# A change to a kernel

A Trainium2 kernel in raw Bass. Each change is traced through the code before it is run; then its result is given, and at the end why.

## The inputs

From the reference program:

~~~python
D_MODEL = 1024
BATCH = 1
SEQ = 2048
DEPTH = 1
DEC_BATCH = 8
DEC_SEQ = 4
PAST_LEN = 2048
PAGE_SIZE = 128
PLE_DIM = 256
N_HEADS_SB = 8
HEAD_DIM_SB = 64
D_SB = N_HEADS_SB * HEAD_DIM_SB
N_GROUPS_MLP = 8
GROUP_DIM_MLP = 64
D_MLP = N_GROUPS_MLP * GROUP_DIM_MLP
D_MIX = D_SB + D_MLP
D_IN = 3 * D_SB + 2 * D_MLP
CHUNK = 128
Q_BLOCK = 128
D_FF = 2816
CONV_W = 3
EPS = 1e-6
SB_BIAS_INIT = -7.0
kernel_name = "hymba_stickbreak_chunkmlp_convffn_ple_step"
_drawn_inputs = setup_inputs
def setup_inputs(seed: int = 0) -> dict:
    key = jax.random.key(seed)
    ks = jax.random.split(key, 28)
    f32 = jnp.float32
    nrm = lambda k, shape, scale: jax.random.normal(k, shape, f32) * scale
    n_pages = PAST_LEN // PAGE_SIZE
    n_used = DEC_BATCH * n_pages
    n_phys = n_used + n_used // 4
    page_table = jax.random.permutation(ks[0], n_phys)[:n_used].reshape(DEC_BATCH, n_pages).astype(jnp.int32)
    return {
        "x_prompt": nrm(ks[1], (BATCH, SEQ, D_MODEL), 1.0),
        "x_sample": nrm(ks[2], (DEC_BATCH, DEC_SEQ, D_MODEL), 1.0),
        "cache_k": nrm(ks[3], (DEPTH, n_phys, PAGE_SIZE, N_HEADS_SB, HEAD_DIM_SB), 1.0),
        "cache_v": nrm(ks[4], (DEPTH, n_phys, PAGE_SIZE, N_HEADS_SB, HEAD_DIM_SB), 1.0),
        "state_conv": nrm(ks[5], (DEPTH, DEC_BATCH, CONV_W - 1, D_FF), 1.0),
        "page_table": page_table,
        "p_prompt": nrm(ks[6], (DEPTH, BATCH, SEQ, PLE_DIM), 1.0),
        "p_sample": nrm(ks[7], (DEPTH, DEC_BATCH, DEC_SEQ, PLE_DIM), 1.0),
        "norm_mix_g": 1.0 + nrm(ks[8], (DEPTH, D_MODEL), 0.1),
        "w_in": nrm(ks[9], (DEPTH, D_MODEL, D_IN), D_MODEL ** -0.5),
        "sb_bias": SB_BIAS_INIT + nrm(ks[24], (DEPTH, N_HEADS_SB), 0.5),
        "gn_sb": 1.0 + nrm(ks[10], (DEPTH, D_SB), 0.1),
        "gn_mlp": 1.0 + nrm(ks[11], (DEPTH, D_MLP), 0.1),
        "w_spatial": nrm(ks[12], (DEPTH, N_GROUPS_MLP, CHUNK, CHUNK), CHUNK ** -0.5),
        "b_spatial": 1.0 + nrm(ks[13], (DEPTH, N_GROUPS_MLP, CHUNK), 0.1),
        "w_out": nrm(ks[14], (DEPTH, D_MIX, D_MODEL), D_MIX ** -0.5),
        "norm_ffn_g": 1.0 + nrm(ks[15], (DEPTH, D_MODEL), 0.1),
        "w_up": nrm(ks[16], (DEPTH, D_MODEL, 2 * D_FF), D_MODEL ** -0.5),
        "conv_w": nrm(ks[17], (DEPTH, CONV_W, D_FF), CONV_W ** -0.5),
        "conv_b": nrm(ks[18], (DEPTH, D_FF), 0.02),
        "w_down": nrm(ks[19], (DEPTH, D_FF, D_MODEL), D_FF ** -0.5),
        "norm_ple_g": 1.0 + nrm(ks[20], (DEPTH, D_MODEL), 0.1),
        "w_ple_gate": nrm(ks[21], (DEPTH, D_MODEL, D_MODEL), D_MODEL ** -0.5),
        "w_ple_proj": nrm(ks[22], (DEPTH, PLE_DIM, D_MODEL), PLE_DIM ** -0.5),
        "final_norm_g": 1.0 + nrm(ks[23], (D_MODEL,), 0.1),
    }
def setup_inputs(seed=0):
    import zlib
    import numpy as np
    out = dict(_drawn_inputs(seed))
    spreads = {}
    factors = {'conv_b': 7.062, 'norm_ple_g': 4.627}
    for name, (base, spread) in spreads.items():
        noise = np.random.default_rng([zlib.crc32(name.encode()), seed]).standard_normal(out[name].shape)
        drawn = base * np.exp(spread * noise) if base else spread * noise
        out[name] = __import__('jax').numpy.asarray(drawn.astype(out[name].dtype))
    for name, factor in factors.items():
        out[name] = (out[name] * factor).astype(out[name].dtype)
    return out
~~~

## The kernel

This version passes the check below. Parts that the changes do not touch are left out, as marked.

~~~python
from contextlib import ExitStack
import concourse.bass as bass
from concourse import mybir
F32 = mybir.dt.float32
F32R = mybir.dt.float32r
I32 = mybir.dt.int32
ALU = mybir.AluOpType
ACT = mybir.ActivationFunctionType
AX = mybir.AxisListType
P = 128
BANK = 512
EPS = 1e-6
CHUNK_COLS = 512
class Alloc:
    def __init__(self, nc, ctx, phase):
        self.nc, self.ctx, self.phase, self.sems = nc, ctx, phase, []
    def sb(self, name, shape, dt=F32):
        return self.ctx.enter_context(self.nc.sbuf_tensor(f"{self.phase}_{name}", shape, dt))
    def bank(self, name, shape=(P, BANK)):
        return self.ctx.enter_context(self.nc.psum_tensor(f"{self.phase}_{name}", list(shape), F32))
    def sem(self, name):
        self.sems.append(self.nc.alloc_semaphore(name=f"{self.phase}_{name}"))
        return self.sems[-1]
    def free_sems(self):
        with self.nc.Block() as block:
            @block.gpsimd
            def _(pool):
                self.nc.clear_and_free_semaphores(self.sems)
def f32(ap):
    return ap.bitcast(F32)
def wait_apart(eng, sem, value):
    eng.wait_ge(sem, 1)
    eng.wait_ge(sem, value)
def split_product(nc, out, stat_hi, stat_lo, mov_hi, mov_lo, first, last):
# ... lines 35 to 41 stand in the diff
        ps = m.bank("ps")
        made, loaded, turned, copied = m.sem("made"), m.sem("loaded"), m.sem("turned"), m.sem("copied")
        with nc.Block() as block:
            @block.sync
            def _(sp):
                at = 0
                for name in ("norm_mix_g", "gn_sb", "gn_mlp", "norm_ffn_g", "norm_ple_g", "final_norm_g", "conv_w", "conv_b"):
                    v = T[name]
                    v = v if name == "final_norm_g" else v[0]
                    v = v.rearrange("j (k p) -> (j k) p", p=P) if name == "conv_w" else v.rearrange("(k p) -> k p", p=P)
                    n = v.shape[0]
                    sp.dma_start(rows[at:at + n, :], v).then_inc(loaded, 16)
                    at += n
                assert at == P
# ... lines 56 to 61 stand in the diff
                pool.wait_ge(made, 1)
                nc.gpsimd.affine_select(out=keep["ident"][:, :], in_=keep["ident"][:, :], pattern=[[-1, P]],
                                        compare_op=ALU.is_equal, fill=0.0, base=0, channel_multiplier=1).then_inc(made, 1)
                nc.gpsimd.memset(keep["mean1024"][:, :], 1.0 / 1024)
                nc.gpsimd.memset(keep["mean512"][:, :], 1.0 / 512)
                nc.gpsimd.memset(keep["eps"][:, :], EPS)
            @block.tensor
            def _(pe):
                pe.wait_ge(loaded, 16 * 10)
                pe.wait_ge(made, 2)
                nc.tensor.transpose(ps[:, 0:P], rows[:, :], keep["ident"][:, :]).then_inc(turned, 1)
            @block.vector
            def _(dve):
                dve.wait_ge(turned, 1)
                nc.vector.tensor_copy(keep["cols"][:, :], ps[:, 0:P]).then_inc(copied, 1)
G_MIX, G_OUT, G_FFN, G_PLE, G_FIN, CONV_W0, CONV_B0 = 0, 8, 16, 24, 32, 40, 106
def project_mlp(nc, keep, T, D):
    NT = 17
    with ExitStack() as ctx:
# ... lines 81 to 83 left out
        w_raw = [m.sb(f"w_raw{n}", [P, 4, BANK]) for n in range(2)]
        x_raw = [m.sb(f"x_raw{n}", [P, 1024]) for n in range(2)]
        p_raw = [m.sb(f"p_raw{n}", [P, 256]) for n in range(2)]
# ... lines 87 to 95 left out
        ws = m.sb("ws", [P, 8, P])
        wsT = m.sb("wsT", [P, 8, P])
        wsT32 = m.sb("wsT32", [32, 8, 32])
        bs_raw = m.sb("bs_raw", [8, P])
# ... lines 100 to 108 left out
        ps_acc = [m.bank(f"ps_acc{n}") for n in range(2)]
        ps_x = m.bank("ps_x", (P, 2 * BANK))
        ps_p = m.bank("ps_p")
        ps_o = m.bank("ps_o")
        ps_mix = m.bank("ps_mix")
        ps_junk = m.bank("ps_junk")
        w_loaded = [m.sem(f"w_loaded{n}") for n in range(2)]
        w_hi_done, w_lo_done = m.sem("w_hi_done"), m.sem("w_lo_done")
        s_loaded, s_masked, s_turned, s_copied, s_zeroed, s_small = (
            m.sem(n) for n in ("s_loaded", "s_masked", "s_turned", "s_copied", "s_zeroed", "s_small"))
        x_loaded = [m.sem(f"x_loaded{n}") for n in range(2)]
        p_loaded = [m.sem(f"p_loaded{n}") for n in range(2)]
# ... lines 121 to 129 left out
        v_stored = [m.sem(f"v_stored{n}") for n in range(2)]
        vm_stored = m.sem("vm_stored")
        x_src, p_src = T["x_prompt"][0], T["p_prompt"][0, 0]
        xs_src, ps_src = T["x_sample"].rearrange("b t d -> (b t) d"), T["p_sample"][0].rearrange("b t d -> (b t) d")
        XT, PT, MIXT = (D[n].rearrange("(k p) t -> p k t", p=P) for n in ("XT", "PT", "MIXT"))
        v_out = T["v_prompt"][0, 0].rearrange("t h d -> t (h d)")
# ... lines 136 to 150 stand in the diff
                    sp.dma_start(XT[:, :, at], xT[s][:, :, 0:rows]).then_inc(xT_stored[s], 16)
                    sp.wait_ge(pT_ready, count)
                    sp.dma_start(PT[:, :, at], pT[s][:, :, 0:rows]).then_inc(pT_stored[s], 16)
# ... lines 154 to 171 stand in the diff
                for b in range(8):
                    sp.dma_start(wsT32[4 * b:4 * b + 4, :, 4 * b:4 * b + 4], wsT[0:4, :, 0:4]).then_inc(s_small, 16)
                    sp.dma_start(bs32[4 * b:4 * b + 4, :], bs[0:4, :]).then_inc(s_small, 16)
                with sp.Fori(0, 7) as i:
                    for s in range(2):
                        t = 2 * i + s
# ... lines 178 to 182 left out
                        load(at2, s)
# ... lines 184 to 188 left out
                load(None, 0)
# ... lines 190 to 194 left out
                sp.dma_start(T["mlp_v_sample"][0].rearrange("b t d -> (b t) d"), vm[0][0:32, :]).then_inc(vm_stored, 16)
# ... lines 196 to 201 left out
            @block.gpsimd
            def _(pool):
                nc.gpsimd.memset(wsT32[:, :, :], 0.0).then_inc(s_zeroed, 1)
                pool.wait_ge(s_loaded, 32)
                nc.gpsimd.affine_select(out=ws[:, :, :], in_=ws[:, :, :], pattern=[[0, 8], [-1, P]], compare_op=ALU.is_ge,
                                        fill=0.0, base=0, channel_multiplier=1).then_inc(s_masked, 1)
            @block.tensor
            def _(pe):
                def turn_x(s, loads):
                    pe.wait_ge(x_loaded[s], 16 * loads)
                    for k in range(8):
                        last = nc.tensor.transpose(ps_x[:, k * P:(k + 1) * P], x_raw[s][:, k * P:(k + 1) * P], keep["ident"][:, :])
                    last.then_inc(x_turned, 1)
                    pe.wait_ge(p_loaded[s], 16 * loads)
                    for k in range(2):
                        last = nc.tensor.transpose(ps_p[:, k * P:(k + 1) * P], p_raw[s][:, k * P:(k + 1) * P], keep["ident"][:, :])
                    last.then_inc(p_turned, 1)
                def project(t, s, c, tile0=False):
                    for k in range(8):
                        if tile0 and k % 4 == 0:
                            pe.wait_ge(w_lo_done, 8 * c + k + 4)
                        last = split_product(nc, ps_acc[(3 * s + c) % 2][:, :], x_hi[s][:, k, :], x_lo[s][:, k, :],
# ... lines 224 to 226 left out
                def tile(t, s, next_loads, rows=P, first=False):
                    pe.wait_ge(lo_ready, t + 1)
                    pe.wait_ge(u_ready, t + 1)
                    project(t, s, 0, first)
                    if next_loads is not None:
                        pe.wait_ge(xT_ready, t + 1)
# ... lines 233 to 238 stand in the diff
                    pe.wait_ge(vm_ready, t + 1)
                    if not first:
                        pe.wait_ge(gated, 2 * t)
                    w = wsT if rows == P else wsT32
                    if rows != P:
                        pe.wait_ge(s_small, 16 * 16)
                    for g in range(8):
                        last = nc.tensor.matmul(ps_mix[0:rows, g * 64:g * 64 + 64], w[0:rows, g, 0:rows],
                                                vm[s][0:rows, g * 64:g * 64 + 64], start=True, stop=True)
                    last.then_inc(mixed_ready, 1)
                    project(t, s, 2, first)
                    pe.wait_ge(o_ready, t + 1)
                    if not first:
                        pe.wait_ge(oT_ready, t)
                    for k in range(4):
# ... lines 254 to 266 stand in the diff
                    tile(2 * i, 0, i + 1)
                    tile(2 * i + 1, 1, i + 2)
                tile(14, 0, 8)
                tile(15, 1, 9)
                tile(16, 0, None, 32)
            @block.scalar
            def _(act):
                def prepare(t, s, loads, first=False):
                    act.wait_ge(x_loaded[s], 16 * loads)
                    for half in range(2):
                        if not first or half:
                            act.wait_ge(sq_done, 2 * t + half)
                        nc.scalar.activation(ps_junk[:, :], x_raw[s][:, half * BANK:(half + 1) * BANK], ACT.Square,
                                             accum_out=x_sq[s][:, half:half + 1]).then_inc(sq_done, 1)
# ... lines 281 to 288 left out
                def tile(t, s, next_loads, v_stores, rows=P):
# ... lines 290 to 293 left out
                    nc.scalar.activation(vm[s][:, :], ps_acc[(3 * s) % 2][:, :], ACT.Gelu_apprx_tanh, scale=scale).then_inc(vm_ready, 1)
                    if next_loads is not None:
                        prepare(t + 1, 1 - s, next_loads)
                    act.wait_ge(acc_ready, 3 * t + 2)
                    nc.scalar.activation(u[s][:, :], ps_acc[(3 * s + 1) % 2][:, :], ACT.Gelu_apprx_tanh, scale=scale).then_inc(u_ready, 1)
                    act.wait_ge(gated, 2 * t + 2)
                    nc.scalar.activation(ps_junk[0:rows, :], o[s][0:rows, :], ACT.Square, accum_out=o_sq[s][0:rows, :]).then_inc(osq_done, 1)
                    act.wait_ge(osq_done, t + 1)
                    nc.scalar.activation(o_rms[s][0:rows, :], o_sq[s][0:rows, :], ACT.Sqrt, bias=keep["eps"][0:rows, :],
                                         scale=1.0 / 512).then_inc(rms_done, 1)
                    if next_loads is not None:
                        root_x(t + 1, 1 - s)
                    act.wait_ge(acc_ready, 3 * t + 3)
                    if v_stores is not None:
                        act.wait_ge(v_stored[s], 16 * v_stores)
                    nc.scalar.activation(v[s][:, :], ps_acc[(3 * s + 2) % 2][:, :], ACT.Copy, scale=scale).then_inc(v_ready, 1)
                    act.wait_ge(v_ready, t + 2)
                    dst = v_out[bass.ds(at, P), :] if rows == P else vs_out
                    act.dma_start(dst, v[s][0:rows, :]).then_inc(v_stored[s], 16)
# ... lines 313 to 316 left out
                for c in range(3):
                    for k in range(8):
                        n = 2 * c + k // 4
                        if k % 4 == 0:
                            act.wait_ge(w_loaded[n % 2], 16 * (n // 2 + 1))
                        nc.scalar.activation(w_hi[:, k, c * BANK:(c + 1) * BANK], w_raw[n % 2][:, k % 4, :], ACT.Copy,
# ... lines 323 to 333 left out
            @block.vector
            def _(dve):
# ... lines 336 to 338 left out
                def invert_x(t, s):
                    nc.vector.reciprocal(x_rs[s][:, :], x_rms[s][:, :]).then_inc(rs_ready, 1)
                    dve.wait_ge(rs_ready, t + 1)
                    nc.vector.tensor_scalar(keep["rs"][:, bass.ds(t, 1)], x_rs[s][:, :], 1.0, None, ALU.mult)
# ... lines 343 to 347 left out
                def copy_p(t, s, stores):
                    dve.wait_ge(p_turned, t + 1)
                    if stores is not None:
                        dve.wait_ge(pT_stored[s], 16 * stores)
                    nc.vector.tensor_copy(pT[s][:, :, :].rearrange("p k t -> p (k t)"), ps_p[:, 0:2 * P]).then_inc(pT_ready, 1)
                def tile(t, s, nxt, stores, stores_next, rows=P):
# ... lines 354 to 357 left out
                    b = bs if rows == P else bs32
                    dve.wait_ge(mixed_ready, t + 1)
                    nc.vector.tensor_tensor(
                        o[s][0:rows, :].rearrange("p (g d) -> p g d", g=8), ps_mix[0:rows, :].rearrange("p (g d) -> p g d", g=8),
                        b[0:rows, :].unsqueeze(2).to_broadcast([rows, 8, 64]), ALU.add).then_inc(gated, 1)
                    dve.wait_ge(gated, 2 * t + 1)
                    dve.wait_ge(u_ready, t + 2)
                    nc.vector.tensor_tensor(o[s][0:rows, :], o[s][0:rows, :], u[s][0:rows, :], ALU.mult).then_inc(gated, 1)
                    dve.wait_ge(rms_done, 2 * t + 2)
                    nc.vector.reciprocal(o_rs[s][0:rows, :], o_rms[s][0:rows, :]).then_inc(o_rs_done, 1)
                    dve.wait_ge(o_rs_done, t + 1)
                    nc.vector.tensor_scalar(o[s][0:rows, :], o[s][0:rows, :], o_rs[s][0:rows, :], None, ALU.mult).then_inc(o_ready, 1)
# ... lines 370 to 373 left out
                    if stores is not None:
                        dve.wait_ge(oT_stored[s], 16 * stores)
                    if rows == P:
                        nc.vector.tensor_copy(oT[s][:, :, :].rearrange("p k t -> p (k t)"), ps_o[:, :]).then_inc(oT_ready, 1)
                    else:
                        nc.vector.tensor_copy(oT[s][:, :, 0:rows], ps_o[:, :].rearrange("p (k t) -> p k t", k=4)[:, :, 0:rows])\
# ... lines 380 to 385 left out
                for c in range(3):
                    for k in range(8):
                        n = 2 * c + k // 4
                        dve.wait_ge(w_hi_done, 8 * c + k + 1)
                        nc.vector.scalar_tensor_tensor(
                            w_lo[:, k, c * BANK:(c + 1) * BANK], w_raw[n % 2][:, k % 4, :], keep["cols"][:, G_MIX + k:G_MIX + k + 1],
                            f32(w_hi[:, k, c * BANK:(c + 1) * BANK]), ALU.mult, ALU.subtract).then_inc(w_lo_done, 1)
                    if c == 0:
                        dve.wait_ge(s_turned, 3)
                        nc.vector.tensor_copy(wsT[:, 0:4, :].rearrange("p g t -> p (g t)"), ps_mix[:, :]).then_inc(s_copied, 1)
                        nc.vector.tensor_copy(wsT[:, 4:8, :].rearrange("p g t -> p (g t)"), ps_o[:, :]).then_inc(s_copied, 1)
                        nc.vector.tensor_copy(bs[:, :], ps_acc[1][:, 0:8]).then_inc(s_copied, 1)
# ... lines 398 to 406 left out
def project_qk(nc, keep, T, D):
    with ExitStack() as ctx:
# ... lines 409 to 411 left out
        w_raw = [m.sb(f"w_raw{n}", [P, 4, BANK]) for n in range(4)]
# ... lines 413 to 420 left out
        ps_k, ps_q, ps_kT, ps_qT = (m.bank(n) for n in ("ps_k", "ps_q", "ps_kT", "ps_qT"))
        w_loaded = [m.sem(f"w_loaded{n}") for n in range(4)]
        w_hi_done, w_lo_done, rs_done, hi_ready, lo_ready, k_proj, q_proj, k_ready, q_ready, k_turned, q_turned, kT_ready, qT_ready = (
            m.sem(n) for n in ("w_hi_done", "w_lo_done", "rs_done", "hi_ready", "lo_ready", "k_proj", "q_proj", "k_ready", "q_ready",
                               "k_turned", "q_turned", "kT_ready", "qT_ready"))
        x_loaded, k_stored, kT_stored, qT_stored = (
            [m.sem(f"{n}{s}") for s in range(2)] for n in ("x_loaded", "k_stored", "kT_stored", "qT_stored"))
        XT = D["XT"].rearrange("(k p) t -> p k t", p=P)
        KT, QT = (D[n].rearrange("(k p) t -> p k t", p=P) for n in ("KT", "QT"))
        k_out = T["k_prompt"][0, 0].rearrange("t h d -> t (h d)")
        ks_out = T["k_sample"][0].rearrange("b t h d -> (b t) (h d)")
        w_in = T["w_in"][0].rearrange("(k p) n -> p k n", p=P)
        COLS = (BANK, 0)
        with nc.Block() as block:
            @block.sync
            def _(sp):
                def load(at, s):
                    sp.dma_start(xT[s][:, :, :], XT[:, :, bass.ds(at, P)]).then_inc(x_loaded[s], 16)
                def store(count, at, s, which):
                    ready, src, dst, stored = (kT_ready, kT, KT, kT_stored) if which == "k" else (qT_ready, qT, QT, qT_stored)
                    wait_apart(sp, ready, count)
                    sp.dma_start(dst[:, :, bass.ds(at, P)], src[s][:, :, :]).then_inc(stored[s], 16)
                sp.dma_start(xT[0][:, :, 0:32], XT[:, :, 2048:2080]).then_inc(x_loaded[0], 16)
                sp.dma_start(xT[0][:, :, 32:P], XT[:, :, 0:P - 32]).then_inc(x_loaded[0], 16)
                for n in range(4):
                    c, half = n // 2, n % 2
                    sp.dma_start(w_raw[n][:, :, :], w_in[:, 4 * half:4 * half + 4, COLS[c]:COLS[c] + BANK]).then_inc(w_loaded[n], 16)
                load(0, 1)
                sp.wait_ge(lo_ready, 1)
                load(P, 0)
                with sp.Fori(0, 7) as i:
                    for e in range(2):
                        n, s = 2 * i + 1 + e, 1 - e
                        nxt, at2 = sp.snap(n + 1), sp.snap((n + 1) * P)
                        wait_apart(sp, lo_ready, nxt)
                        load(at2, s)
                        store(nxt, (n - 1) * P, s, "k")
                        store(nxt, (n - 1) * P, s, "q")
                for n in (15, 16):
                    store(n + 1, (n - 1) * P, n % 2, "k")
                    store(n + 1, (n - 1) * P, n % 2, "q")
                for sems in (kT_stored, qT_stored):
                    for s in range(2):
                        sp.wait_ge(sems[s], 16 * 8)
            @block.tensor
            def _(pe):
                def project(out, s, c, first, ready):
                    for kt in range(8):
                        if first and kt % 4 == 0:
                            pe.wait_ge(w_lo_done, 8 * c + kt + 4)
                        last = split_product(nc, out[:, :], x_hi[s][:, kt, :], x_lo[s][:, kt, :],
                                             w_hi[:, kt, c * BANK:(c + 1) * BANK], w_lo[:, kt, c * BANK:(c + 1) * BANK],
                                             kt == 0, kt == 7)
                    last.then_inc(ready, 1)
                def turn(out, src, signal):
                    for kt in range(4):
                        last = nc.tensor.transpose(out[:, kt * P:(kt + 1) * P], src[:, kt * P:(kt + 1) * P], keep["ident"][:, :])
                    last.then_inc(signal, 1)
                def turn_q(n, s):
                    pe.wait_ge(q_ready, n + 1)
                    if not (isinstance(n, int) and n == 0):
                        pe.wait_ge(qT_ready, n)
                    turn(ps_qT, q[s], q_turned)
                def tile(n, s, first=False):
                    pe.wait_ge(lo_ready, n + 1)
                    if not first:
                        pe.wait_ge(k_ready, n)
                    project(ps_k, s, 0, first, k_proj)
                    if not first:
                        turn_q(n - 1, 1 - s)
                    project(ps_q, s, 1, first, q_proj)
                    pe.wait_ge(k_ready, n + 1)
                    if not first:
                        pe.wait_ge(kT_ready, n)
                    turn(ps_kT, k[s], k_turned)
                tile(0, 0, True)
                tile(1, 1)
                tile(2, 0)
                with pe.Fori(1, 8) as i:
                    tile(2 * i + 1, 1)
                    tile(2 * i + 2, 0)
                turn_q(16, 0)
            @block.scalar
            def _(act):
                def tile(n, s, stores, rows=P):
                    at = None if rows != P else (n - 1) * P if isinstance(n, int) else act.snap((n - 1) * P)
                    act.wait_ge(rs_done, n + 1)
                    act.wait_ge(k_proj, n + 1)
                    if stores is not None:
                        act.wait_ge(k_stored[s], 16 * stores)
                    nc.scalar.activation(k[s][:, :], ps_k[:, :], ACT.Copy, scale=x_rs[s][:, 0:1]).then_inc(k_ready, 1)
                    act.wait_ge(k_ready, n + 1)
                    act.dma_start(ks_out if rows != P else k_out[bass.ds(at, P), :], k[s][0:rows, :]).then_inc(k_stored[s], 16)
                    act.wait_ge(q_proj, n + 1)
                    nc.scalar.activation(q[s][:, :], ps_q[:, :], ACT.Copy, scale=x_rs[s][:, 1:2]).then_inc(q_ready, 1)
                for c in range(2):
                    for kt in range(8):
                        n = 2 * c + kt // 4
                        if kt % 4 == 0:
                            act.wait_ge(w_loaded[n], 16)
                        nc.scalar.activation(w_hi[:, kt, c * BANK:(c + 1) * BANK], w_raw[n][:, kt % 4, :], ACT.Copy,
                                             scale=keep["cols"][:, G_MIX + kt:G_MIX + kt + 1]).then_inc(w_hi_done, 1)
                tile(0, 0, None, 32)
                tile(1, 1, None)
                tile(2, 0, 1)
                with act.Fori(1, 8) as i:
                    tile(2 * i + 1, 1, i)
                    tile(2 * i + 2, 0, i + 1)
                act.wait_ge(k_stored[0], 16 * 9)
                act.wait_ge(k_stored[1], 16 * 8)
            @block.vector
            def _(dve):
                def prepare(n, s, loads, rs_at):
                    dve.wait_ge(x_loaded[s], 16 * loads)
# ... lines 535 to 537 left out
                    rs = keep["rs"][:, bass.ds(rs_at, 1)]
# ... lines 539 to 554 left out
                for c in range(2):
                    for kt in range(8):
                        n = 2 * c + kt // 4
                        dve.wait_ge(w_hi_done, 8 * c + kt + 1)
                        nc.vector.scalar_tensor_tensor(
                            w_lo[:, kt, c * BANK:(c + 1) * BANK], w_raw[n][:, kt % 4, :], keep["cols"][:, G_MIX + kt:G_MIX + kt + 1],
                            f32(w_hi[:, kt, c * BANK:(c + 1) * BANK]), ALU.mult, ALU.subtract).then_inc(w_lo_done, 1)
# ... lines 562 to 580 left out
def attend_prompt(nc, keep, T, D):
# ... lines 582 to 589 left out
    with ExitStack() as ctx:
# ... lines 591 to 605 left out
        ps_o = [m.bank(f"ps_o{s}") for s in range(2)]
# ... lines 607 to 617 left out
        def iterations(eng, tick, drain=True):
# ... lines 619 to 638 left out
        with nc.Block() as block:
            @block.sync
            def _(sp):
                def load(h):
                    rows = bass.ds(64 * h, 64)
                    for raw, src in ((k_raw, D["KT"]), (q_raw, D["QT"])):
                        for half in range(2):
                            sp.dma_start(raw[64 * half:64 * half + 64, :], src[rows, :]).then_inc(loaded, 16)
                def load_v(h, slot):
                    sp.dma_start(v[slot][:, :, :].unsqueeze(2), v_src[:, :, bass.ds(h, 1), :]).then_inc(v_loaded[slot], 16)
# ... lines 649 to 679 left out
            def _(pool):
                nc.gpsimd.memset(far[:, :], 0.0).then_inc(made, 1)
                nc.gpsimd.memset(ssum[:, :], 0.0).then_inc(made, 1)
                for n in range(4):
                    nc.gpsimd.memset(rest[n][:, :], 0.0).then_inc(rest_zeroed, 1)
                pool.wait_ge(made, 2)
                nc.gpsimd.affine_select(out=far[:, :], in_=far[:, :], pattern=[[-1, P]], compare_op=ALU.is_gt,
                                        fill=-float(2 ** 100), base=0, channel_multiplier=1).then_inc(made, 1)
            @block.tensor
            def _(pe):
# ... lines 690 to 710 left out
                def turn(it, s, r):
                    at, _ = group_of(it, s, r)
# ... lines 713 to 763 left out
            def _(act):
# ... lines 765 to 802 left out
                def quad_out(it, quad):
                    act.wait_ge(o_ready, 8 * it + quad + 1)
                    act.wait_ge(oT_stored[quad % 2], 64 * it + 16 * (quad // 2) + 16)
                    nc.scalar.activation(oT[quad % 2][:, :], ps_o[quad % 2][0:64, :], ACT.Copy).then_inc(oT_done, 1)
                    act.wait_ge(sum_done, 8 * it + quad + 1)
                    nc.scalar.activation(sq[:, :], ps_o[quad % 2][0:64, :], ACT.Square).then_inc(osq_done, 1)
# ... lines 809 to 820 left out
            def _(dve):
# ... lines 822 to 864 left out
                nc.vector.tensor_copy(ident_r[:, :], keep["ident"][:, :]).then_inc(cast, 1)
# ... lines 866 to 872 left out
def attend_sample(nc, keep, T, D):
    GROUPS, PB, STEPS, RING = 2, 4, 16, 8
    KEYS = 2048
    with ExitStack() as ctx:
# ... lines 877 to 887 left out
        row_query, before = m.sb("row_query", [P, 4]), m.sb("before", [P, 4])
# ... lines 889 to 893 left out
        ps_new, ps_o = m.bank("ps_new"), m.bank("ps_o")
# ... lines 895 to 905 left out
        def load_pages(eng, g, part, odd):
            with eng.Fori(0, STEPS // RING) as turn:
                for slot in range(odd, RING, 2):
                    wait_apart(eng, page_used, eng.snap(2 * STEPS * g + STEPS * part + RING * turn + slot + 1))
# ... lines 910 to 914 left out
        with nc.Block() as block:
            @block.sync
            def _(sp):
                with sp.Fori(0, GROUPS) as g:
                    for part in range(2):
                        if part == 1:
                            wait_apart(sp, o_ready, sp.snap(g + 1))
                            sp.dma_start(v_new[:, :, :], v_src[:, bass.ds(PB * g, PB), :]).then_inc(v_loaded, 16)
                        load_pages(sp, g, part, 0)
                sp.wait_ge(mix_done, GROUPS + 1)
                sp.dma_start(D["MIXT"][0:512, 2048:2080].rearrange("(k p) t -> p k t", p=P), mixT[:, :, :]).then_inc(stored, 16)
                sp.wait_ge(rs_done, 1)
                sp.dma_start(D["RSB"][:, 2048:2080], rms[:, :]).then_inc(stored, 16)
                sp.wait_ge(stored, 32)
            @block.tensor
            def _(pe):
# ... lines 931 to 942 left out
                with pe.Fori(0, GROUPS) as g:
# ... lines 944 to 972 left out
                    nc.tensor.transpose(ps_t[0][0:4, 0:P], beta[:, KEYS:KEYS + 4], keep["ident"][:, :]).then_inc(a_turned, 1)
# ... lines 974 to 998 left out
            def _(act):
                def sigmoid(g, j):
                    cols = slice(j * BANK, (j + 1) * BANK)
                    act.wait_ge(z_done, STEPS * g + PB * (j + 1) + 2)
                    nc.scalar.activation(beta[:, cols], ps_z[j][:, :], ACT.Sigmoid, bias=row_bias[:, :]).then_inc(b_done, 1)
                    act.wait_ge(b_done, 4 * g + j + 1)
                    if j < 3:
                        nc.scalar.activation(rest[:, cols], beta[:, cols], ACT.Identity, scale=-1.0, bias=1.0).then_inc(rest_done, 1)
                act.sem_inc(kT_odd, 1)
                act.wait_ge(masks, N_MASKS)
                with act.Fori(0, GROUPS) as g:
                    for k in range(STEPS):
                        for p in (1, 3):
                            act.wait_ge(turned, 4 * STEPS * g + 4 * k + p + 1)
                            if p == 1:
                                act.wait_ge(z_done, STEPS * g + k + 1)
                            nc.scalar.activation(kT4[k % 2][:, :, p * P:(p + 1) * P], ps_t[1][:, :].rearrange("p (h t) -> p h t", h=4),
                                                 ACT.Copy).then_inc(kT_odd, 1)
                        if k % PB == 0 and k:
                            sigmoid(g, k // PB - 1)
                    sigmoid(g, 3)
                    act.wait_ge(new_done, g + 1)
                    nc.scalar.activation(beta[:, KEYS:KEYS + 4], ps_new[:, 0:4], ACT.Sigmoid, bias=row_bias[:, :]).then_inc(b_new_done, 1)
                    act.wait_ge(new_masked, g + 1)
                    nc.scalar.activation(rest[:, 1536:KEYS + 4], beta[:, 1536:KEYS + 4], ACT.Identity, scale=-1.0, bias=1.0).then_inc(rest_done, 1)
                    for r in (1, 3):
                        act.wait_ge(a_turned, 5 * g + r + 1)
                        nc.scalar.activation(aT[:, 4 * r:4 * r + 4, :], ps_t[1][:, :].rearrange("p (k t) -> p k t", k=4), ACT.Copy)\
                            .then_inc(aT_odd, 1)
                act.wait_ge(mean_ready, 1)
                nc.scalar.activation(rms[:, :], ps_new[:, 0:32], ACT.Sqrt, bias=keep["eps"][:, :]).then_inc(rms_done, 1)
            @block.gpsimd
            def _(pool):
                nc.gpsimd.memset(q_block[:, :, :, :], 0.0).then_inc(masks, 1)
                with pool.Fori(0, GROUPS) as g:
                    for part in range(2):
                        load_pages(pool, g, part, 1)
            @block.vector
            def _(dve):
                ident = keep["ident"]
                nc.vector.tensor_reduce(row_head[:, :], ident[:, :].rearrange("p (b h q) -> p h b q", b=PB, h=8), AX.XY, ALU.add).then_inc(masks, 1)
                nc.vector.tensor_reduce(row_query[:, :], ident[:, :].rearrange("p (b h q) -> p q b h", b=PB, h=8), AX.XY, ALU.add).then_inc(masks, 1)
# ... lines 1041 to 1052 left out
                with dve.Fori(0, GROUPS) as g:
                    cols = bass.ds(4 * PB * g, 4 * PB)
                    for h in range(8):
                        rows, hp = slice(64 * (h % 2), 64 * (h % 2) + 64), h // 2
# ... lines 1057 to 1088 left out
def finish_tokens(nc, keep, T, D):
    NB, TB, NJ = 5, 416, 22
# ... lines 1091 to 1095 left out
    with ExitStack() as ctx:
# ... lines 1097 to 1104 left out
        p_raw = m.sb("p_raw", [P, 2, TB])
# ... lines 1106 to 1122 left out
        h_loaded, mix_loaded, p_loaded, rs_loaded, st_loaded, st_turned, st_ready, carry_zero = (
            m.sem(n) for n in ("h_loaded", "mix_loaded", "p_loaded", "rs_loaded", "st_loaded", "st_turned", "st_ready", "carry_zero"))
# ... lines 1125 to 1139 left out
        with nc.Block() as block:
            @block.sync
            def _(sp):
# ... lines 1143 to 1169 left out
                sp.dma_start(state_raw, T["state_conv"][0].rearrange("b w f -> (b w) f")).then_inc(st_loaded, 16)
# ... lines 1171 to 1176 left out
                sp.dma_start(T["conv_prompt"][0, 0], out_rows[0:2, :]).then_inc(rows_stored, 16)
                sp.dma_start(T["conv_sample"][0].rearrange("b w f -> (b w) f"), out_rows[2:18, :]).then_inc(rows_stored, 16)
                sp.wait_ge(rows_stored, 32)
            @block.gpsimd
            def _(pool):
                pool.sem_inc(lo_split, 4)
                nc.gpsimd.memset(carry[:, :, :], 0.0).then_inc(carry_zero, 1)
                with pool.Fori(0, NB * SLABS // 4) as q4:
                    for k in range(4):
                        pool.wait_ge(hi_split, 4 * q4 + k + 1)
                        nc.gpsimd.tensor_tensor(w_lo[k][:, :], raw[k][:, :], f32(w_hi[k][:, :]), ALU.subtract).then_inc(lo_split, 1)
            @block.tensor
            def _(pe):
# ... lines 1190 to 1215 left out
                def turn_out(b):
                    for tt in range(4):
                        w = P if tt < 3 else 32
                        for half in range(2):
                            n = 2 * tt + half
                            pe.wait_ge(y_ready, 8 * b + 4 * half + 4)
# ... lines 1222 to 1270 left out
                    done = nc.tensor.transpose(ps_t[0][:, 16 * j:16 * j + 16], state_raw[:, j * P:(j + 1) * P], keep["ident"][0:16, 0:16])
# ... lines 1272 to 1279 left out
                for n in range(6):
# ... lines 1281 to 1284 left out
                    for j in range(4 * n, min(4 * n + 4, NJ)):
                        done = nc.tensor.transpose(ps_t[n % 2][0:18, (j % 4) * P:(j % 4 + 1) * P], last_rows[:, j, :], keep["ident"][:, :])
                    done.then_inc(rows_turned, 1)
            @block.scalar
            def _(act):
# ... lines 1290 to 1309 left out
                def load_mix(at):
                    act.dma_start(mix[:, :, :], MIXT[:, :, bass.ds(at, TB)]).then_inc(mix_loaded, 16)
                    act.dma_start(rs_sb[:, :], D["RSB"][:, bass.ds(at, TB)]).then_inc(rs_loaded, 16)
                def load_x(b, at):
                    wait_apart(act, mix_lo, 8 * b + 8)
                    act.dma_start(mix[:, :, :], XT[:, :, bass.ds(at, TB)]).then_inc(h_loaded, 16)
                    act.dma_start(p_raw[:, :, :], PT[:, :, bass.ds(at, TB)]).then_inc(p_loaded, 16)
                def way_out(b, at, last):
                    for tt in range(4):
                        w = P if tt < 3 else 32
                        for half in range(2):
                            n = 2 * tt + half
                            act.wait_ge(y_turned, 8 * b + n + 2)
                            act.wait_ge(y_stored[n % 4], 32 * b + 16 * (n // 4) + 16)
                            nc.scalar.activation(y[n % 4][0:w, :], ps_t[half][0:w, :], ACT.Copy).then_inc(y_copied, 1)
                            act.wait_ge(y_copied, 8 * b + n + 3)
                            cols = slice(half * BANK, (half + 1) * BANK)
                            dst = (T["y_sample"].rearrange("b t d -> (b t) d")[:, cols] if last and tt == 3 else
                                   T["y_prompt"][0][bass.ds(at + tt * P, w), cols])
                            act.dma_start(dst, y[n % 4][0:w, :]).then_inc(y_stored[n % 4], 16)
                def out_acts(b, behind_at):
                    if behind_at is not None:
# ... lines 1332 to 1335 left out
                def other_acts(b, last):
# ... lines 1337 to 1342 left out
                    with act.Fori(0, NJ // 2) as jj:
                        for e in range(2):
# ... lines 1345 to 1348 left out
                            nc.scalar.activation(f_hi[:, bass.ds(j, 1), :], u[e][:, 0:TB].unsqueeze(1), ACT.Copy).then_inc(fhi_done, 1)
# ... lines 1350 to 1352 left out
                    for q in range(4):
# ... lines 1354 to 1359 left out
                        if q == 2 and not last:
                            load_x(b + 1, nxt)
# ... lines 1362 to 1369 left out
                load_x(0, 0)
# ... lines 1371 to 1384 left out
            @block.vector
            def _(dve):
# ... lines 1387 to 1453 left out
                def other_steps(b, last):
# ... lines 1455 to 1466 left out
                    def up_pair(q4, jj, first=False):
                        for e in range(2):
# ... lines 1469 to 1477 left out
                            copy(gate[:, 0:2], carry[:, bass.ds(j, 1), :].rearrange("p a t -> p (a t)")).then_inc(conv_step, 1)
                            g_acc = acc[(UU + 2 * e) % 4]
                            if not last:
                                mult(gate[:, 2:TB + 2], g_acc[:, 0:TB], rs[:, :]).then_inc(acc_free, 1)
                                dve.wait_ge(acc_free, UNITS * b + UU + 2 * j + 5)
                                copy(carry[:, bass.ds(j, 1), :].rearrange("p a t -> p (a t)"), gate[:, TB:TB + 2])\
                                    .then_inc(conv_step, 1)
                                conv(c[e][:, 0:TB], gate, TB, base, 2)
                            else:
                                tp = TB - 32
                                copy(gate_s[:, :, 0:2], state[:, bass.ds(j, 1), :].rearrange("p a (b w) -> p (a b) w", w=2))\
# ... lines 1489 to 1494 left out
                                copy(last_rows[:, bass.ds(j, 1), 0:2].rearrange("p a t -> p (a t)"), gate[:, tp:tp + 2])\
                                    .then_inc(conv_step, 1)
                                copy(last_rows[:, bass.ds(j, 1), 2:18].rearrange("p a (b w) -> p (a b) w", w=2),
# ... lines 1498 to 1507 left out
                            nc.vector.tensor_tensor(f_lo[:, bass.ds(j, 1), :], u[e][:, 0:TB].unsqueeze(1), f32(f_hi[:, bass.ds(j, 1), :]),
# ... lines 1509 to 1512 left out
                    for mt in range(8):
# ... lines 1514 to 1517 left out
                        if mt == 7:
                            dve.wait_ge(p_loaded, 16 * b + 16)
                            nc.vector.tensor_copy(f_hi[:, 0:2, :], p_raw[:, :, :]).then_inc(p_hi, 1)
                            dve.wait_ge(p_hi, b + 1)
                            nc.vector.tensor_tensor(f_lo[:, 0:2, :], p_raw[:, :, :], f32(f_hi[:, 0:2, :]), ALU.subtract).then_inc(p_lo, 1)
# ... lines 1523 to 1559 left out
def program(nc, T):
    D = {n: nc.dram_tensor(n, s, F32, kind="Internal").ap() for n, s in
         (("XT", (1024, 2080)), ("PT", (256, 2080)), ("MIXT", (1024, 2080)), ("QT", (512, 2048)), ("KT", (512, 2048)),
          ("RSB", (P, 2080)))}
    with ExitStack() as ctx:
        m = Alloc(nc, ctx, "keep")
        keep = {
            "ident": m.sb("ident", [P, P]), "mean1024": m.sb("mean1024", [P, P]), "mean512": m.sb("mean512", [P, P]),
            "eps": m.sb("eps", [P, 1]), "cols": m.sb("cols", [P, P]), "rs": m.sb("rs", [P, 17]),
# ... lines 1569 to 1575 stand in the diff
        attend_sample(nc, keep, T, D)
        finish_tokens(nc, keep, T, D)
_OUTS = (
    ("y_prompt", (1, 2048, 1024)), ("y_sample", (8, 4, 1024)),
    ("k_prompt", (1, 1, 2048, 8, 64)), ("v_prompt", (1, 1, 2048, 8, 64)),
    ("k_sample", (1, 8, 4, 8, 64)), ("v_sample", (1, 8, 4, 8, 64)),
    ("conv_prompt", (1, 1, 2, 2816)), ("conv_sample", (1, 8, 2, 2816)), ("mlp_v_sample", (1, 8, 4, 512)),
)
def kernel(**inputs):
# ... lines 1585 to 1588 left out
    arrays, T = {}, {}
    for name, value in inputs.items():
        a = np.ascontiguousarray(value)
        arrays[f"in_{name}_dram"] = a
        T[name] = nc.dram_tensor(f"in_{name}_dram", a.shape, mybir.dt.from_np(a.dtype), kind="ExternalInput").ap()
    for name, shape in _OUTS:
        T[name] = nc.dram_tensor(f"out_{name}_dram", shape, F32, kind="ExternalOutput").ap()
    program(nc, T)
    got = run_bass_kernel_spmd(nc, [arrays], core_ids=[0]).results[0]
    return tuple(got[f"out_{name}_dram"] for name, _ in _OUTS)
~~~

## The check

Each version is built for the chip and then run in the instruction-level simulator with its race detector on. The run must end, and the outputs must be finite and agree with the reference within bounds. A version can fail by a data race, a semaphore race, a deadlock, NaN or inf, wrong values, a read of memory that it has not written, or a refusal by the build. The simulator fills memory that was never written with NaN and refuses most reads of bytes that still belong to an earlier tile.

## Change 1, to the kernel above

~~~diff
--- before.py
+++ after.py
@@ -35,7 +35,7 @@
     nc.tensor.matmul(out, stat_hi, mov_hi, start=first, stop=False)
     nc.tensor.matmul(out, stat_hi, mov_lo, start=False, stop=False)
     return nc.tensor.matmul(out, stat_lo, mov_hi, start=False, stop=last)
-def constants(nc, keep, T):
+def constants(nc, keep, T, first_loads):
     with ExitStack() as ctx:
         m = Alloc(nc, ctx, "const")
         rows = m.sb("rows", [P, P])
@@ -56,6 +56,9 @@
                 sp.dma_start(keep["page_table"][0:1, :], T["page_table"].rearrange("b n -> (b n)").rearrange("(a n) -> a n", a=1)).then_inc(loaded, 16)
                 sp.dma_start(keep["sb_bias"][:, :], T["sb_bias"][0:1, :].to_broadcast([P, 8])).then_inc(loaded, 16)
                 sp.wait_ge(loaded, 16 * 10)
+            @block.scalar
+            def _(act):
+                first_loads(act)
             @block.gpsimd
             def _(pool):
                 nc.gpsimd.memset(keep["ident"][:, :], 1.0).then_inc(made, 1)
@@ -136,15 +139,29 @@
         vs_out = T["v_sample"][0].rearrange("b t h d -> (b t) (h d)")
         w_in = T["w_in"][0].rearrange("(k p) n -> p k n", p=P)
         COLS = (2048, 1536, 1024)
+        def load_x(eng, at, s):
+            rows = P if at is not None else 32
+            a = x_src[bass.ds(at, P), :] if at is not None else xs_src
+            eng.dma_start(x_raw[s][0:rows, :], a).then_inc(x_loaded[s], 16)
+        def load_p(eng, at, s):
+            rows = P if at is not None else 32
+            b = p_src[bass.ds(at, P), :] if at is not None else ps_src
+            eng.dma_start(p_raw[s][0:rows, :], b).then_inc(p_loaded[s], 16)
+        def load_half(eng, n):
+            c, half = divmod(n, 2)
+            eng.dma_start(w_raw[n % 2][:, :, :], w_in[:, 4 * half:4 * half + 4, COLS[c]:COLS[c] + BANK]).then_inc(w_loaded[n % 2], 16)
+        def first_loads(act):
+            load_x(act, 0, 0)
+            load_half(act, 0)
+            load_half(act, 1)
+            load_p(act, 0, 0)
+        constants(nc, keep, T, first_loads)
         with nc.Block() as block:
             @block.sync
             def _(sp):
                 def load(at, s):
-                    rows = P if at is not None else 32
-                    a = x_src[bass.ds(at, P), :] if at is not None else xs_src
-                    b = p_src[bass.ds(at, P), :] if at is not None else ps_src
-                    sp.dma_start(x_raw[s][0:rows, :], a).then_inc(x_loaded[s], 16)
-                    sp.dma_start(p_raw[s][0:rows, :], b).then_inc(p_loaded[s], 16)
+                    load_x(sp, at, s)
+                    load_p(sp, at, s)
                 def store_turned(count, at, s, rows=P):
                     at = bass.ds(at, rows)
                     wait_apart(sp, xT_ready, count)
@@ -154,18 +171,12 @@
                 def store_o(count, at, s, rows=P):
                     sp.wait_ge(oT_ready, count)
                     sp.dma_start(MIXT[:, 4:8, bass.ds(at, rows)], oT[s][:, :, 0:rows]).then_inc(oT_stored[s], 16)
-                load(0, 0)
-                for c in range(3):
-                    for half in range(2):
-                        n = 2 * c + half
-                        if n >= 2:
-                            sp.wait_ge(w_lo_done, 4 * (n - 1))
-                        sp.dma_start(w_raw[n % 2][:, :, :],
-                                     w_in[:, 4 * half:4 * half + 4, COLS[c]:COLS[c] + BANK]).then_inc(w_loaded[n % 2], 16)
-                    if c == 0:
-                        sp.dma_start(ws[:, :, :], T["w_spatial"][0].rearrange("g t s -> t g s")).then_inc(s_loaded, 16)
-                        sp.dma_start(bs_raw[:, :], T["b_spatial"][0]).then_inc(s_loaded, 16)
-                        load(P, 1)
+                sp.dma_start(ws[:, :, :], T["w_spatial"][0].rearrange("g t s -> t g s")).then_inc(s_loaded, 16)
+                sp.dma_start(bs_raw[:, :], T["b_spatial"][0]).then_inc(s_loaded, 16)
+                load(P, 1)
+                for n in range(2, 6):
+                    sp.wait_ge(w_lo_done, 4 * (n - 1))
+                    load_half(sp, n)
                 store_turned(1, 0, 0)
                 sp.wait_ge(s_copied, 3)
                 sp.wait_ge(s_zeroed, 1)
@@ -233,6 +244,7 @@
                         pe.wait_ge(pT_ready, t + 1)
                         turn_x(1 - s, next_loads)
                     if first:
+                        turn_spatial()
                         pe.wait_ge(s_copied, 3)
                     pe.wait_ge(v_ready, t + 1)
                     project(t, s, 1, first)
@@ -254,13 +266,14 @@
                         last = nc.tensor.transpose(ps_o[:, k * P:k * P + rows], o[s][0:rows, k * P:(k + 1) * P],
                                                    keep["ident"][0:rows, 0:rows])
                     last.then_inc(o_turned, 1)
+                def turn_spatial():
+                    pe.wait_ge(s_masked, 1)
+                    for half in range(2):
+                        for g in range(4):
+                            last = nc.tensor.transpose((ps_mix, ps_o)[half][:, g * P:(g + 1) * P], ws[:, 4 * half + g, :], keep["ident"][:, :])
+                        last.then_inc(s_turned, 1)
+                    nc.tensor.transpose(ps_acc[1][:, 0:8], bs_raw[:, :], keep["ident"][0:8, 0:8]).then_inc(s_turned, 1)
                 turn_x(0, 1)
-                pe.wait_ge(s_masked, 1)
-                for half in range(2):
-                    for g in range(4):
-                        last = nc.tensor.transpose((ps_mix, ps_o)[half][:, g * P:(g + 1) * P], ws[:, 4 * half + g, :], keep["ident"][:, :])
-                    last.then_inc(s_turned, 1)
-                nc.tensor.transpose(ps_acc[1][:, 0:8], bs_raw[:, :], keep["ident"][0:8, 0:8]).then_inc(s_turned, 1)
                 tile(0, 0, 1, first=True)
                 tile(1, 1, 2)
                 with pe.Fori(1, 7) as i:
@@ -1569,7 +1582,6 @@
             "page_table": m.sb("page_table", [1, P], I32), "sb_bias": m.sb("sb_bias", [P, 8]),
             "qT_s": m.sb("qT_s", [P, 4, 32]), "kT_s": m.sb("kT_s", [P, 4, 32]),
         }
-        constants(nc, keep, T)
         project_mlp(nc, keep, T, D)
         project_qk(nc, keep, T, D)
         attend_prompt(nc, keep, T, D)
~~~

### Trace

1. The diff, hunk by hunk.
 - Hunk 1: `constants` takes a fourth argument, `first_loads`.
 - Hunk 2: the block in `constants` gains a scalar stream that calls `first_loads(act)`.
 - Hunk 3: in `project_mlp`, `load_x`, `load_p`, `load_half` and `first_loads` are defined. They touch `x_raw`, `p_raw`, `w_raw`, `x_loaded`, `p_loaded` and `w_loaded`. `constants(nc, keep, T, first_loads)` is then called before the main block, inside the phase's `with ExitStack() as ctx`.
 - Hunk 4: the sync queue now starts with `ws`, `bs_raw`, `load(P, 1)`, then weight halves 2 to 5.
 - Hunk 5: `tile(..., first=True)` calls `turn_spatial()` before `pe.wait_ge(s_copied, 3)`.
 - Hunk 6: the spatial transposes move into `turn_spatial`. Their outputs are `ps_mix`, `ps_o` and `ps_acc[1][:, 0:8]`.
 - Hunk 7: the call of `constants` in `program` goes away.

2. Names and closures. `first_loads` reads `x_src`, `p_src`, `w_in`, `COLS` and the tile lists. `x_src` and `p_src` are set beside the semaphores, and `w_in` and `COLS` stand directly above the new functions. `x_raw`, `p_raw` and `w_raw` are created at the top of the phase. All of them exist when `constants` is called. `bass.ds(0, P)` in `load_x(act, 0, 0)` takes rows 0 to 127, since `at is not None` holds for 0. This closes.

3. Legality of the new DMAs. The scalar queue may issue plain DMAs. `w_raw[n]` is [128, 4, 512] fp32 and its source has the same shape, so there is no cast. Names in `constants` carry the prefix `const_`, so no name clashes with this phase's. This closes.

4. Weight halves by hand. `load_half(act, 0)` gives c=0, half=0, into `w_raw[0]`, raising `w_loaded[0]` to 16. n=1 gives `w_raw[1]`, with `w_loaded[1]` at 16. In the main block n=2 waits for `w_lo_done >= 4`, n=3 for 8, n=4 for 12 and n=5 for 16. The ACT waits are `16 * (n // 2 + 1)`: 16 for n=0 and 1, 32 for n=2 and 3, 48 for n=4 and 5. The totals match the three loads per slot.
 Does the second load on one semaphore overlap the first? `w_lo_done >= 4` follows `w_hi_done`, which follows `w_loaded[0] >= 16`, so the first load has landed. This closes.

5. Input tiles. `x_loaded[0]` and `p_loaded[0]` each get 16 from `first_loads`. `load(P, 1)` raises the slot 1 pair to 16. `turn_x(0, 1)` waits for 16 on both slot 0 semaphores. The counts are those of the removed `load(0, 0)`.

6. Does anything in `constants` wait for the new DMAs? Its sync stream waits only for `loaded >= 160`. The data are consumed later behind `x_loaded`, `p_loaded` and `w_loaded`, so completion is covered by those full counts, as the Trainium skill's DMA page requires. No race appears.

7. Order on the PE in the first tile. `project(0, 0, 0, True)` writes `ps_acc[0]`, because (3*0+0)%2 = 0. It waits for `w_lo_done` 4 and 8, which DVE produces before its own `dve.wait_ge(s_turned, 3)`. `turn_spatial` then writes `ps_acc[1]`, `ps_mix` and `ps_o`. `project(0, 0, 1, True)` writes `ps_acc[1]` only after `s_copied >= 3`.
 Is there a cycle through `pe.wait_ge(lo_ready, 1)`, which now precedes the spatial transposes? DVE would have to raise `lo_ready` for tile 0 before its c=0 wait on `s_turned`. The DVE lines between `tile` and the c loop are left out, so the place of that first split is not shown. No finding rests on it.
 The extra `turn_x(1, 1)` between them writes `ps_x` and `ps_p` only, behind `xT_ready` and `pT_ready`. The printed lines do not show when those are raised for tile 0 either.

8. Space on SBUF. `constants` keeps `rows`, [128, 128] fp32 = 512 bytes per partition, live beside the phase's tiles. The full SBUF total cannot be formed, since many allocations are left out. The growth is small.

9. Space in PSUM. `constants` also holds `ps = m.bank("ps")`, which the diff does not alter. With the default `shape=(P, BANK)` it takes 512 fp32 = 2048 bytes per partition, one bank. Before the change it was alive alone and released when `constants` returned, ahead of `project_mlp`. Which banks are alive at the new call?
 - `ps_acc = [m.bank(...) for n in range(2)]`: 2 × 2048 = 4096 bytes.
 - `ps_x = m.bank("ps_x", (P, 2 * BANK))`: 1024 fp32 = 4096 bytes, running sum 8192.
 - `ps_p`: 2048, sum 10240.
 - `ps_o`: 2048, sum 12288.
 - `ps_mix`: 2048, sum 14336.
 - `ps_junk`: 2048, sum 16384.
 The Trainium skill's PSUM page gives 8 banks of 2 KiB, 16 KiB per partition. The phase already holds all 16384 bytes when it reaches the new call.

10. Could any of those banks be free at that point? `Alloc.bank` enters each tensor into `self.ctx`, and a tensor entered that way lives until its ExitStack closes. The call stands at the indentation of `with nc.Block() as block:`, whose body uses `ps_acc`, `ps_x` and the others, so the phase's stack is still open. `constants` opens its own `ExitStack` and enters one more PSUM tensor on top: 16384 + 2048 = 18432 bytes, nine banks against eight. Nothing in the diff shrinks `ps` or makes it borrow one of the phase's banks. The allocation cannot be met, and it happens while the program is built.

11. The remaining place: `program` no longer calls `constants` before `project_mlp`, but `keep` is fully allocated first, and the constants' block ends before the main block begins. `ident` and `cols` are written before their use. This closes.

12. Ranking. The ninth PSUM bank is certain on every schedule and is met while instructions are still being created, before any race or deadlock search. The `lo_ready` order of step 7 is only an open question and would come later. The forecast is that the build stops with no PSUM space for `const_ps`.

Verdict before the run: the build refuses it (chance of passing: 3 in 100).

### Result

The version was refused by the build.

~~~text
AssertionError: ran out of PSUM while allocating tensor const_ps (dt.float32[128, 512])
  line 1585, in program: project_mlp(nc, keep, T, D)
  line 158, in project_mlp: constants(nc, keep, T, first_loads)
  line 42, in constants: ps = m.bank("ps")
  line 20, in bank: return self.ctx.enter_context(self.nc.psum_tensor(f"{self.phase}_{name}", list(shape), F32))
~~~

## Trying a fix

Steps 9 and 10 found it: `const_ps`, [128, 512] fp32, is the ninth bank, asked for at line 42 by the call at line 158. A repair can lend `constants` a phase bank; `ps_mix` suits, since the main block first writes it in `turn_spatial`, behind DVE's `w_lo_done`.

~~~diff
--- before.py
+++ after.py
@@ -36,9 +36,8 @@
     nc.tensor.matmul(out, stat_hi, mov_lo, start=False, stop=False)
     return nc.tensor.matmul(out, stat_lo, mov_hi, start=False, stop=last)
-def constants(nc, keep, T, first_loads):
+def constants(nc, keep, T, first_loads, ps):
     with ExitStack() as ctx:
         m = Alloc(nc, ctx, "const")
         rows = m.sb("rows", [P, P])
-        ps = m.bank("ps")
         made, loaded, turned, copied = m.sem("made"), m.sem("loaded"), m.sem("turned"), m.sem("copied")
         with nc.Block() as block:
@@ -156,5 +155,5 @@
             load_half(act, 1)
             load_p(act, 0, 0)
-        constants(nc, keep, T, first_loads)
+        constants(nc, keep, T, first_loads, ps_mix)
         with nc.Block() as block:
             @block.sync
~~~

The total returns to 16384 bytes, eight banks. The constants' transpose and copy use `ps_mix` before the main block starts, and the spatial transposes later overwrite it. `rows` was allocated before the refusal, so SBUF holds it. The main risk is a deadlock hidden so far: `turn_spatial` now stands behind `lo_ready`, `xT_ready` and `pT_ready`, and these must likely be raised before DVE's wait for `s_turned`, in lines left out. That weighs moderately. Chance of passing: 80 in 100.

The patched version passed the check.

The pass confirms that eight banks suffice and that, in the simulator, `turn_spatial` behind `lo_ready`, `xT_ready` and `pT_ready` does not deadlock, a point on which the forecast guessed at left-out lines; the patched version was not run on a chip. The patch cures the fault and gives up nothing of the change: the early loads and the later `turn_spatial` stay. `ps_junk`, first written by the main block's `ACT.Square`, would be another bank to lend.

## Why change 1 failed

The deciding rule is the size of PSUM on the Trainium skill's PSUM page, eight banks of 2 KiB per partition, counted over every tensor whose `ExitStack` is still open. The code supplies the count.

In the passing kernel the call stood in `program` before `project_mlp`, and the `with ExitStack()` of `constants` gave its bank back before the phase took its eight.

On a chip. The build refuses this version, so no program exists and nothing reaches a chip.

The trace in hindsight. The forecast was right, and steps 9 and 10 decided it. Step 7 left the place of the first `lo_ready` open on left-out lines. The patched version keeps that PE order unchanged and ran to the end, so no deadlock lies there in the simulator. Step 8 could not form the SBUF total; the message arises at `ps`, one line after `rows` was allocated, so `rows` fitted.

To carry over. When a setup routine that allocates its own PSUM bank is moved inside a phase, add its banks to those that every `ExitStack` open at the call already holds and compare the sum with eight.
